# A change to a kernel

A Trainium2 kernel in raw Bass. Each change is traced through the code before it is run; then its result is given, and at the end why.

## The inputs

From the reference program:

~~~python
D_MODEL = 1024
BATCH = 1
SEQ = 512
DEPTH = 2
DEC_BATCH = 8
DEC_SEQ = 8
PAST_LEN = 1024
PAGE_SIZE = 128
N_A = DEPTH // 2
N_B = DEPTH - N_A
DN_HEADS = 6
DN_DK = 128
DN_DV = 128
DN_CONV = 4
DN_CHUNK = 64
DN_QKV = DN_HEADS * (2 * DN_DK + DN_DV)
DN_WIDTH = DN_HEADS * DN_DV
SB_HEADS = 12
SB_DH = 64
SB_WIDTH = SB_HEADS * SB_DH
SB_BIAS_INIT = -9.0
Q_BLOCK = 128
N_MEM = 256
MEM_HEADS = 4
MEM_DH = 64
MEM_WIDTH = MEM_HEADS * MEM_DH
D_FF = 2816
FFN_CONV = 3
EPS = 1e-6
A_DN_COLS = DN_QKV + DN_WIDTH + 2 * DN_HEADS
A_IN_COLS = A_DN_COLS + MEM_WIDTH
A_MIX = DN_WIDTH + MEM_WIDTH
B_IN_COLS = SB_WIDTH + MEM_WIDTH
B_MIX = SB_WIDTH + MEM_WIDTH
kernel_name = "yoco_deltanet_stickbreaking_decoder_step"
~~~

The reference program's inputs, by name, type and shape:

~~~text
x_prompt: float32 [1, 512, 1024]
x_sample: float32 [8, 8, 1024]
mem_prompt: float32 [1, 256, 1024]
cache_k: float32 [80, 128, 12, 64]
cache_v: float32 [80, 128, 12, 64]
page_table: int32 [8, 8]
cache_mem_k: float32 [2, 8, 256, 4, 64]
cache_mem_v: float32 [2, 8, 256, 4, 64]
state_dn: float32 [1, 8, 6, 128, 128]
state_dn_conv: float32 [1, 8, 3, 2304]
state_ffn_conv: float32 [2, 8, 2, 5632]
norm_mix_pre: float32 [2, 1024]
norm_mix_post: float32 [2, 1024]
norm_ffn_pre: float32 [2, 1024]
norm_ffn_post: float32 [2, 1024]
w_in_a: float32 [1, 1024, 3340]
w_out_a: float32 [1, 1024, 1024]
dn_conv_w: float32 [1, 4, 2304]
dn_a_log: float32 [1, 6]
dn_dt_bias: float32 [1, 6]
dn_o_gain: float32 [1, 128]
kv_norm: float32 [1024]
w_kv: float32 [1024, 1536]
w_in_b: float32 [1, 1024, 1024]
w_out_b: float32 [1, 1024, 1024]
sb_bias: float32 [1, 12]
mem_norm: float32 [2, 1024]
w_mem_kv: float32 [2, 1024, 512]
ffn_w_up: float32 [2, 1024, 5632]
ffn_conv_w: float32 [2, 3, 5632]
ffn_conv_b: float32 [2, 5632]
ffn_w_down: float32 [2, 2816, 1024]
~~~

## The kernel

This version passes the check below. Parts that the changes do not touch are left out, as marked.

~~~python
from contextlib import ExitStack
import numpy as np
import concourse.bass as bass
from concourse import mybir
from concourse.alu_op_type import AluOpType as ALU
ACT = mybir.ActivationFunctionType
F32 = mybir.dt.float32
F32R = mybir.dt.float32r
I32 = mybir.dt.int32
AX_X = mybir.AxisListType.X
P = 128
D_MODEL = 1024
KD = D_MODEL // P
SEQ = 512
DEC_B, DEC_T = 8, 8
NS = DEC_B * DEC_T
NT = SEQ + NS
# ... lines 18 to 20 left out
DN_TAPS, FF_TAPS = 4, 3
# ... lines 22 to 26 left out
PAGES = 8
NC = PAGES + 1
QC = 2 * DEC_T
ZW = PAGES * P + NS
# ... lines 31 to 42 left out
class Steps:
    def __init__(self, sem, names):
        self.sem, self.names, self.n, self.next = sem, names, len(names), 0
    def mark(self, name):
        assert self.names[self.next % self.n] == name, (name, self.names[self.next % self.n])
        self.next += 1
        return 1
    def at(self, name, turn=0):
        return (turn + 1) * self.n + self.names.index(name) + 1
    def skip(self, eng, turn, *names):
        for name in names:
            self.mark(name)
        before = self.at(names[0], turn) - 1
        if before:
            eng.wait_ge(self.sem, before)
        eng.sem_inc(self.sem, len(names))
SETS = 6
# ... lines 60 to 62 left out
def constants():
# ... lines 64 to 71 left out
    row, col = np.arange(P)[:, None, None], np.arange(NS)[None, None, :]
    batch = np.array([[2 * block_of(k, r // 32)[0] + r % 32 // 16 for k in range(SETS)] for r in range(P)])[:, :, None]
# ... lines 74 to 80 left out
UNITS = dict(UNIT_PLAN)
# ... lines 82 to 101 left out
def build(nc, d):
    with ExitStack() as ctx:
# ... lines 104 to 107 left out
        PB = ctx.enter_context(nc.psum_tensor("PB", [P, 8, 512], F32))
        hT = sb("hT", P, KD, NT)
        at = nc.sbuf_base
# ... lines 111 to 140 left out
        pages = sb("pages", 1, DEC_B * PAGES, dt=I32)
        ones, ident = common[:, 0:P], common[:, P:2 * P]
# ... lines 143 to 146 left out
        strict8 = pconst[:, P + SEQ:P + SEQ + SETS * NS]
        pick = pconst[:, P + SEQ + SETS * NS:P + SEQ + SETS * NS + 2 * SB_H].rearrange("p (k h) -> p k h", k=2)
        CSB = P + SEQ + SETS * NS + 2 * SB_H
# ... lines 150 to 242 left out
        mask4 = small[0:NS, 44:48]
        vmask = [a[0:NS, :, :].rearrange("p h n -> p (h n)")[:, 0:512].rearrange("p (b n) -> p b n", b=4)
# ... lines 245 to 248 left out
        def bank(b, rows=P, T=P):
            return PB[0:rows, b, 0:3 * P].rearrange("p (h n) -> p h n", h=3)[:, :, 0:T]
        def steps(prefix, table):
            return {e: Steps(sem(f"{prefix}_{e}"), names.split()) for e, names in table.items()}
        def dn_table(n, sample):
# ... lines 254 to 263 left out
            if sample:
                pe += "sv0 sv1 nt0 nt1 o0 o1 sa0 sb0 sa1 sb1 os0 os1 "
                pe += " ".join(f"sa{h} sb{h}" for h in range(2, DN_H))
            else:
                pe += "vn0 vn1 o0 o1 s0 s1 os0 os1"
# ... lines 269 to 287 left out
            return dict(pe=pe, act=act, dve=dve, pool=pool)
        dn_p = steps("dn", dn_table(LEVELS, False))
        dn_s = steps("dns", dn_table(LEVELS_S, True))
# ... lines 291 to 314 left out
        def act_rstd(act, dst, b, lo, n):
            return nc.scalar.activation(dst[:, lo:lo + n], PB[:, 4 + b, 0:n], ACT.Ln, bias=epsc, scale=1.0 / D_MODEL)
# ... lines 317 to 341 left out
        def act_mem_value(act, dst, bank_):
            for t in range(2):
                last = nc.scalar.activation(dst(t), PB[:, bank_, t * P:(t + 1) * P], ACT.Copy, scale=rcm[:, t:t + 1])
# ... lines 345 to 369 left out
        def act_scaled(act, name, k, m, dst, part=None):
            g = GAINS.index(name)
            for b in range(2) if part is None else (part,):
                last = nc.scalar.activation(dst[:, k, PART[b]], PB[:, 2 * b + m, 0:HALF], ACT.Copy, scale=gains[:, g, k:k + 1])
# ... lines 374 to 407 left out
        def act_x_of(act, name, c):
            _, h, _ = PLACE[name]
            nc.scalar.activation(h[:, c, :], hT[:, c, :], ACT.Copy,
# ... lines 411 to 425 left out
        def act_pre(act, name, after, b, c):
# ... lines 427 to 430 left out
            nc.scalar.activation(h[:, c, PART[b]], hT[:, c, PART[b]], ACT.Copy,
# ... lines 432 to 504 left out
        def act_hi(act, name, i, k, first=0):
# ... lines 506 to 509 left out
            nc.scalar.activation(wparts[:, 0, k, :], ring[:, k, :], ACT.Copy).then_inc(hi_ready, 1)
# ... lines 511 to 520 left out
        def act_xhi(act, name, ready, chunks=None):
            x, h, _ = PLACE[name]
            for c in chunks or range(dict(XSPLIT)[name]):
                ready(c)
                nc.scalar.activation(h[:, hi_at(name, c), :], x[:, c, :], ACT.Copy).then_inc(xhi, 1)
        def hi_at(name, c):
            return hi_row[c] if name.startswith("down") else c
        def x_lo(eng, ops, name, chunks=None):
            x, h, lo = PLACE[name]
            for c in chunks or range(dict(XSPLIT)[name]):
# ... lines 531 to 623 left out
        def pe_split(pe, name, pairs=None, end=None, between=None):
# ... lines 625 to 631 left out
            def turn_v(i, k, first=False):
# ... lines 633 to 635 left out
                for t in range(NCH + 1):
                    m = P if t < NCH else NS
                    last = nc.tensor.transpose(PB[0:m, 6 + t // NCH, t % NCH * P:(t % NCH + 1) * P],
                                               vstage[k][:, t * P:t * P + m], ident)
# ... lines 640 to 727 left out
        def act_conv(act):
            cb, u0, wts = conv_base["in_a"], UNIT0["in_a"], dnw
            with act.Fori(0, QKV // 2) as i:
                for k in range(2):
# ... lines 732 to 736 left out
                    nc.scalar.activation(acc[:, k, 0:SEQ], rawp[:, k, 0:SEQ], ACT.Copy, scale=w)
                    nc.scalar.activation(acc[:, k, SEQ:NT].rearrange("p (b t) -> p b t", b=DEC_B), raws[:, k, :, 0:DEC_T],
                                         ACT.Copy, scale=w).then_inc(tapped, 1)
# ... lines 740 to 747 left out
        def act_ffn(act, layer, ahead):
            name = f"up{layer}"
            u0, cb, wts = UNIT0[name], conv_base[name], ffw[:, layer, :, :]
            def turn(i):
                for k in range(2):
# ... lines 753 to 757 left out
                    nc.scalar.activation(acc[:, k, 0:SEQ], rawp[:, k, 0:SEQ], ACT.Copy, scale=w)
                    nc.scalar.activation(acc[:, k, SEQ:NT].rearrange("p (b t) -> p b t", b=DEC_B), raws[:, k, :, 0:DEC_T],
                                         ACT.Copy, scale=w).then_inc(tapped, 1)
                act.wait_ge(conv_done, 2 * i + (cb + 3))
                nc.scalar.activation(gate, acc[:, 0, :], ACT.Gelu_apprx_tanh,
                                     bias=scalar_of(wts, 2 * i, FF_TAPS)).then_inc(gated, 2)
# ... lines 764 to 855 left out
        TILES = [(P, 0, NCH), (NS, NCH, NCH + 1)]
        baP = PB[:, 6, 0:(NCH + 1) * 2 * DN_H].rearrange("p (t x) -> p t x", x=2 * DN_H)
        rcP = [PB[:, 7, t * P:(t + 1) * P] for t in range(NCH)] + [PB[:, 6, P:2 * P]]
        row_factor = [PB[:, 7, 0:NCH * P:P], PB[0:NS, 6, P:P + 1]]
# ... lines 860 to 868 left out
        def pe_turn_tokens(pe):
            pe.wait_ge(ba_out, 1)
            for t in range(NCH + 1):
                m = min(P, NT - t * P)
                nc.tensor.transpose(baP[0:m, t, :], ba_rows[:, t * P:t * P + m], ident[0:2 * DN_H, 0:2 * DN_H])
                last = nc.tensor.transpose(rcP[t][0:m, :], rstd_in[:, t * P:t * P + m], ident)
# ... lines 875 to 889 left out
        def act_tokens(act):
# ... lines 891 to 899 left out
            for m, a, b in TILES:
                last = nc.scalar.activation(tX[0:m, a:b, :], tX[0:m, a:b, :], ACT.Ln, bias=onec[0:m, :])
# ... lines 902 to 973 left out
        def dn_pe(pe, s, c, before, levels, T, sample):
# ... lines 975 to 1007 left out
            def kt(g):
                wait("act", f"eg{g}")
                for h in range(3):
                    last = nc.tensor.transpose(bank(6 + g, T, P)[:, h, :], kn[:, 3 * g + h, 0:T], ident)
                last.then_inc(S_, mark(f"kt{g}"))
            def vt(g):
                wait("pool", "vst")
                wait("dve", f"lb{g}")
                for h in range(3):
                    last = nc.tensor.transpose(bank(4 + g, T, P)[:, h, :], vst[:, 3 * g + h, 0:T], ident)
                last.then_inc(S_, mark(f"vt{g}"))
            def t0(g):
                wait("dve", f"tt0{g}")
                for h in range(3):
                    last = nc.tensor.transpose(bank(2 * g, T, T)[:, h, :], TT[0:T, 3 * g + h, 0:T], ident[0:T, 0:T])
                last.then_inc(S_, mark(f"t0{g}"))
            for step, g in ((kk, 0), (kq, 0), (kk, 1), (kt, 0), (kt, 1), (kq, 1), (vt, 0), (t0, 0), (vt, 1), (t0, 1)):
                step(g)
            for l in range(1, levels):
                if l > 1:
                    wait("pool", f"bt{l}")
                for g in G:
                    if l == 1:
                        wait("pool", f"bt1_{g}")
                        wait("act", f"t0{g}")
# ... lines 1033 to 1103 left out
            for g in G:
                wait("act", f"nt{g}")
                pe.wait_ge(mem_out, NCH + 4 + g)
                for h in range(3):
                    last = nc.tensor.transpose(bank(2 + g, T, P)[:, h, :], Tm[:, 3 * g + h, T:], ident)
                last.then_inc(S_, mark(f"nt{g}"))
            for g in G:
                wait("act", f"vn{g}")
                nc.tensor.matmul(bank(4 + g, P, T), ident, heads(Tm, g, P, T), start=True, stop=False)
# ... lines 1113 to 1129 left out
        def dn_act(act, s, c, before, levels, T, sample, cols):
# ... lines 1131 to 1140 left out
            for g in G:
                f = factors[:, :, 3 * g:3 * g + 3, 0:T]
                wait("pe", f"ss{g}")
                nc.scalar.activation(f, PB[:, 2 * g:2 * g + 2, 0:3 * P].rearrange("p a (h n) -> p a h n", h=3)[:, :, :, 0:T], ACT.Ln,
                                     bias=epsc).then_inc(S_, mark(f"l{g}"))
# ... lines 1146 to 1152 left out
            for g in G:
                wait("pe", f"t0{g}")
                nc.scalar.activation(heads(Tm, g, T, T), bank(2 * g, T, T), ACT.Copy).then_inc(S_, mark(f"t0{g}"))
            for l in range(1, levels):
                for g in G:
                    wait("pe", f"m{l}_{g}")
                    nc.scalar.activation(heads(M1, g, T, T), bank(g, T, T), ACT.Copy).then_inc(S_, mark(f"m{l}_{g}"))
            if not sample:
                for g in G:
                    wait("pe", f"wt{g}")
                    nc.scalar.activation(heads(WTn, g, P, T), bank(g, P, T), ACT.Copy, scale=-1.0).then_inc(S_, mark(f"wt{g}"))
                for g in G:
                    wait("pe", f"vn{g}")
                    nc.scalar.activation(heads(vnew, g, T, P), bank(2 + g, T, P), ACT.Copy).then_inc(S_, mark(f"vn{g}"))
            else:
                for g in G:
                    wait("pe", f"wt{g}")
                    nc.scalar.activation(qdec[:, 3 * g:3 * g + 3, T:], bank(g, P, T), ACT.Copy,
                                         scale=-1.0).then_inc(S_, mark(f"wt{g}"))
                for g in G:
                    wait("pe", f"sv{g}")
                    nc.scalar.activation(heads(Tm, g), bank(4 + g), ACT.Copy).then_inc(S_, mark(f"nt{g}"))
# ... lines 1175 to 1177 left out
                for g in G:
                    wait("pe", f"nt{g}")
                    nc.scalar.activation(heads(vnew, g, T, P), bank(2 + g, T, P), ACT.Copy).then_inc(S_, mark(f"vn{g}"))
# ... lines 1181 to 1183 left out
            for g in G:
                wait("pe", f"os{g}")
                nc.scalar.activation(heads(ro, g, P, T), bank(2 + g if sample else g, P, T), ACT.Ln, bias=epsc,
# ... lines 1187 to 1190 left out
        def dn_dve(dve, s, c, before, levels, T, sample, cols, out):
# ... lines 1192 to 1215 left out
            def tt0(g):
                wait("pool", f"bt0_{g}")
                nc.vector.tensor_tensor(heads(TT, g, T, T), ident[0:T, 0:T].unsqueeze(1).to_broadcast([T, 3, T]),
# ... lines 1219 to 1222 left out
            def at(g):
                wait("pe", f"kq{g}")
                nc.vector.tensor_tensor(heads(gamT, g, T, T), bank(2 * g + 1, T, T), heads(gamT, g, T, T), ALU.mult).then_inc(S_, mark(f"at{g}"))
# ... lines 1226 to 1289 left out
        def dn_pool(pool, s, c, before, levels, T, sample, vcols):
# ... lines 1291 to 1304 left out
            a, b = six(ident[0:T, 0:T], 0)
# ... lines 1306 to 1339 left out
        def dn_run(eng, e, fn, extra, after=lambda i, value: None):
# ... lines 1341 to 1347 left out
            fn(eng, dn_s, NCH, (dn_p, NCH - 1), LEVELS_S, NS, True, *extra(NCH))
# ... lines 1349 to 1374 left out
        def pe_mem(pe, layer):
# ... lines 1376 to 1395 left out
            def turn(t):
# ... lines 1397 to 1399 left out
                for x in range(8 if t < NCH else 4):
                    last = nc.tensor.transpose(PB[:, 4 + x // 4, (x % 4) * P:(x % 4 + 1) * P],
                                               prob[t % 2][:, x // 2, (x % 2) * P:(x % 2 + 1) * P], ident)
# ... lines 1403 to 1415 left out
            def sample_mixed():
# ... lines 1417 to 1426 left out
                for x in range(4):
                    last = nc.tensor.transpose(PB[:, 6, x * P:(x + 1) * P], prob[0][:, 2 + x // 2, x % 2 * P:(x % 2 + 1) * P],
                                               ident)
# ... lines 1430 to 1447 left out
        def act_mem(act, layer):
            def exped(t):
                act.wait_ge(m_maxed, nth(layer, t))
                if t >= 2:
                    act.wait_ge(m_turned, nth(layer, t - 2))
                for h in range(4 if t < NCH else 2):
                    src = (PB[:, 2 * (t % 2) + h // 2, (h % 2) * N_MEM:(h % 2 + 1) * N_MEM] if t < NCH
                           else PB[:, h, 0:N_MEM])
                    last = nc.scalar.activation(prob[t % 2][:, h, :], src, ACT.Exp, bias=vmax[t % 2][:, h:h + 1],
                                                accum_out=vsum[t % 2][:, h:h + 1])
                last.then_inc(m_exped, 1)
            def copied(t):
                act.wait_ge(m_turned, nth(layer, t))
                if t >= 2:
                    act.wait_ge(m_mixed, nth(layer, t - 2))
                if t < NCH:
                    nc.scalar.activation(probT[t % 2][:, :, :], PB[:, 4:6, :].rearrange("p a (x t) -> p (a x) t", t=P),
                                         ACT.Copy).then_inc(m_copied, 1)
                else:
                    nc.scalar.activation(probT[0][:, 0:4, :], PB[:, 4, :].rearrange("p (x t) -> p x t", x=4),
                                         ACT.Copy).then_inc(m_copied, 1)
            def put(t):
                act.wait_ge(m_mixed, nth(layer, t))
                nc.scalar.activation(mixT[:, 6:8, t * P:(t + 1) * P],
                                     PB[:, 6 + t % 2, 0:2 * P].rearrange("p (f t) -> p f t", f=2), ACT.Copy).then_inc(m_out, 1)
            exped(0)
            exped(1)
            for t in range(NCH):
                copied(t)
                if t:
                    put(t - 1)
                if t + 2 <= NCH:
                    exped(t + 2)
            copied(NCH)
            put(NCH - 1)
            act.wait_ge(m_mixed, nth(layer, NCH))
            nc.scalar.activation(prob[0][:, 2:4, :], PB[:, 2:4, 0:N_MEM], ACT.Copy).then_inc(m_moved, 1)
            act.wait_ge(m_back, layer + 1)
            for e in range(2):
                for f in range(MEMC):
                    h = 2 * f + e
                    src = PB[64 * e:64 * e + 64, 6, :].rearrange("p (g f b x) -> p g f b x", g=2, f=MEMC, b=4)
                    last = nc.scalar.activation(
                        mixT[64 * e:64 * e + 64, 6 + f, SEQ:NT].rearrange("p (g b t) -> p g b t", g=2, b=4),
                        src[:, :, f, :, 8 * h:8 * h + 8], ACT.Copy)
            last.then_inc(m_out, 1)
        def dve_mem(dve, layer):
            def maxed(t):
                dve.wait_ge(m_scored, nth(layer, t))
                if t >= 2:
                    dve.wait_ge(m_exped, nth(layer, t - 2))
                if t < NCH:
                    nc.vector.tensor_reduce(vmax[t % 2], PB[:, 2 * (t % 2):2 * (t % 2) + 2, :].rearrange("p a (e m) -> p (a e) m", e=2),
                                            AX_X, ALU.max, negate=True).then_inc(m_maxed, 1)
                else:
                    nc.vector.tensor_reduce(vmax[0][:, 0:2], PB[:, 0:2, 0:N_MEM], AX_X, ALU.max, negate=True).then_inc(m_maxed, 1)
            def scaled(t):
                n = 4 if t < NCH else 2
                dve.wait_ge(m_exped, nth(layer, t))
                nc.vector.reciprocal(vrec[t % 2][:, 0:n], vsum[t % 2][:, 0:n]).then_inc(dv.sem, dv.inc())
                dve.wait_ge(dv.sem, dv.value)
                nc.vector.tensor_tensor(prob[t % 2][:, 0:n, :], prob[t % 2][:, 0:n, :],
                                        vrec[t % 2][:, 0:n].unsqueeze(2).to_broadcast([P, n, N_MEM]),
                                        ALU.mult).then_inc(m_scaled, 1)
            maxed(0)
            maxed(1)
            for t in range(NCH + 1):
                scaled(t)
                if t + 2 <= NCH:
                    maxed(t + 2)
        def pool_mem(pool, layer):
            if layer:
                for e in range(2):
                    nc.gpsimd.tensor_copy(qblk[64 * e:64 * e + 64, :, :, 8 * e:8 * e + 8],
                                          mixT[64 * e:64 * e + 64, 0:SBC, SEQ:NT].rearrange("p c (b t) -> p c b t", b=DEC_B))
            for h in range(4):
                e = h % 2
                last = nc.gpsimd.tensor_copy(qmblk[64 * e:64 * e + 64, h // 2, :, 8 * h:8 * h + 8],
                                             mq[64 * e:64 * e + 64, h // 2, SEQ:NT].rearrange("p (b t) -> p b t", b=DEC_B))
            last.then_inc(m_asked, 1)
            pool.wait_ge(m_asked, layer + 1)
# ... lines 1529 to 1535 stand in the diff
        sP = [stats[:, 0:1280], stats[:, 1280:2560]]
        col_in_bank = [0, 0, 0, 384]
        GROUPS = [(0,), (1, 3), (2,)]
        FILLS = [f"c{e}{i}" for e in range(2) for i in range(3)] + [f"z{i}" for i in range(6)] + ["v"]
        PAST = PAGES * P
        zS, sS = membuf[:, 0:ZW], membuf[:, ZW:2 * ZW]
        wT = membuf[:, 2 * ZW:2 * ZW + NC * P].rearrange("p (c r) -> p c r", c=NC)
        oS = membuf[:, 3328:3328 + 2 * P]
        qz = big[:, 12288:12288 + DEC_B * SBC * 32].rearrange("p (b f x) -> p b f x", b=DEC_B, f=SBC)
        SLOTS, GRAN = 6, 2048
        page_in = [[sem(f"{q}page_in{i}") for i in range(SLOTS)] for q in ("sp_", "pool_")]
        page_used = sem("page_used")
        q_ready, bias_ready = sem("q_ready"), sem("bias_ready")
        grans = [("k", 0, x % 2, x // 2) for x in range(4)]
        for k in range(SETS):
            if k + 1 < SETS:
                grans += [("k", k + 1, x % 2, x // 2) for x in range(4)]
            grans += [("v", k, x // 2, x % 2) for x in range(4)]
        gran_no = {g: n for n, g in enumerate(grans)}
        gran_pages = [8 if g[1] % 3 == 1 else 4 for g in grans]
        def narrow(n):
            return int(grans[n][1] % 3 == 1)
        def slot(n):
            return big[:, n % SLOTS * GRAN:(n % SLOTS + 1) * GRAN]
        def landed(n):
            return 16 * sum(gran_pages[m] for m in range(n % SLOTS, n + 1, SLOTS) if narrow(m) == narrow(n))
        def gran_cols(n, g):
            k = grans[n][1]
            if k % 3 == 1:
                return slot(n).rearrange("p (r c n) -> p r c n", r=2, c=4)[:, g // 2, :, g % 2 * P:(g % 2 + 1) * P]
            return slot(n).rearrange("p (c n) -> p c n", c=4)[:, :, g * P:(g + 1) * P]
        def fill_no(p, name):
            at = FILLS.index(name)
            if p == PAIRS - 1 and name == "v":
                at -= 6
            return 6 + 13 * p + at if p >= 0 else at - 6
        def filling(n):
            if n < 6:
                return -1, FILLS[6 + n]
            p, at = divmod(n - 6, 13)
            return p, "v" if p == PAIRS - 1 and at == 6 else FILLS[at]
        def bank_of(p, name):
            return fill_no(p, name) % 4
        def wait_bank(pe, p, name):
            n = fill_no(p, name) - 4
            if n < 0:
                return
            q, was = filling(n)
            if was == "v":
                pe.wait_ge(hd["act"].sem, hd["act"].at("o", q))
            else:
                pe.wait_ge(hd["dve"].sem, hd["dve"].at(was.replace("c", "d").replace("z", "e"), q))
        def region(bank_, j):
            return PB[:, bank_, col_in_bank[j]:col_in_bank[j] + SEQ - j * P]
        def zreg(a, j):
            return a[:, zoff[j]:zoff[j] + SEQ - j * P]
        def zbuf(p, e):
            return zP[2 * (p % 2) + e]
        halves_of = [slice(0, 64), slice(64, 128)]
        def pe_pair_z(pe, p):
            s = hd["pe"]
            for i, js in enumerate(GROUPS):
                for e in range(2):
                    wait_bank(pe, p - 1, f"z{2 * i + e}")
                for x, j in enumerate(js):
                    for e, half in enumerate(halves_of):
                        last = nc.tensor.matmul(region(bank_of(p - 1, f"z{2 * i + e}"), j), kvT[half, p, j * P:(j + 1) * P],
                                                mixT[half, p, j * P:SEQ], start=True, stop=True)
                        if x == len(js) - 1:
                            last.then_inc(s.sem, s.mark(f"z{2 * i + e}"))
        def pe_head_c(pe, p, e):
            s = hd["pe"]
            pe.wait_ge(hd["dve"].sem, hd["dve"].at(f"x{e}", p - 1))
            for i, js in enumerate(GROUPS):
                wait_bank(pe, p, f"c{e}{i}")
                for j in js:
                    r, behind = region(bank_of(p, f"c{e}{i}"), j), range(j + 1, NCH)
                    last = nc.tensor.matmul(r, suffix, zreg(sP[e], j), start=True, stop=not behind)
                    for jj in behind:
                        last = nc.tensor.matmul(r[:, (jj - j) * P:], ones, zreg(sP[e], jj), start=False, stop=jj == NCH - 1)
                last.then_inc(s.sem, s.mark(f"c{e}{i}"))
        def pe_pair_v(pe, p):
            s = hd["pe"]
            pe.wait_ge(hd["act"].sem, hd["act"].at("w1", p))
            wait_bank(pe, p, "v")
            for j in range(NCH):
                for e, half in enumerate(halves_of):
                    last = nc.tensor.matmul(PB[half, bank_of(p, "v"), j * P:SEQ], vtok[:, j, p * P + half.start:p * P + half.stop],
                                            zreg(zbuf(p, e), j), start=j == 0, stop=j == NCH - 1)
            last.then_inc(s.sem, s.mark("v"))
        def pe_set_z(pe, k):
            S = st["pe"]
            if k == 0:
                pe.wait_ge(q_ready, 1)
            for span in range(2):
                if k and span == 0:
                    pe.wait_ge(st["act"].sem, st["act"].at("t0", k - 1))
                if k and span == 1:
                    pe.wait_ge(st["dve"].sem, st["dve"].at("t1", k - 1))
                for bb in range(2):
                    n = gran_no["k", k, bb, span]
                    pe.wait_ge(page_in[narrow(n)][n % SLOTS], landed(n))
                    for g in range(4):
                        pair, f = block_of(k, g)
                        last = nc.tensor.matmul(PB[32 * g:32 * g + 32, 4 + span, :].rearrange("p (c n) -> p c n", c=4),
                                                qz[:, 2 * pair + bb, f, :], gran_cols(n, g), start=bb == 0, stop=bb == 1)
                    last.then_inc(page_used, 1)
            if k:
# ... lines 1644 to 1656 stand in the diff
        def pe_set_t(pe, k):
            S = st["pe"]
            pe.wait_ge(st["act"].sem, st["act"].at("xw", k))
            for u in range(2):
                for c in range(4):
# ... lines 1662 to 1668 stand in the diff
                pe.wait_ge(st["dve"].sem, st["dve"].at("t1", k))
                pe.wait_ge(st["act"].sem, st["act"].at("m", k))
            else:
                pe.wait_ge(st["act"].sem, st["act"].at("yn", k))
            for span in range(2):
                n = gran_no["v", k, bb, span]
                pe.wait_ge(page_in[narrow(n)][n % SLOTS], landed(n))
                for c in range(4):
                    for g in range(4):
                        last = nc.tensor.matmul(PB[32 * g:32 * g + 32, 6 + bb, 0:P], wT[:, 4 * span + c, 32 * g:32 * g + 32],
                                                gran_cols(n, g)[:, c, :], start=span == 0 and c == 0, stop=False)
                last.then_inc(page_used, 1)
            for g in range(4):
                f = block_of(k, g)[1]
                last = nc.tensor.matmul(PB[32 * g:32 * g + 32, 6 + bb, 0:P], wT[0:NS, PAGES, 32 * g:32 * g + 32],
                                        vnew64[0:NS, f * P:(f + 1) * P], start=False, stop=True)
# ... lines 1685 to 1691 stand in the diff
            st["pe"].skip(pe, -1, "a0", "a1")
# ... lines 1693 to 1714 stand in the diff
            act.wait_ge(hd["dve"].sem, hd["dve"].at(f"d{e}2", p))
            nc.scalar.activation(zbuf(p, e), zbuf(p, e), ACT.Exp).then_inc(s.sem, s.mark(f"w{e}"))
        def act_head_s(act, p, e):
            s = hd["act"]
            act.wait_ge(hd["dve"].sem, hd["dve"].at(f"m{e}", p - 1))
            nc.scalar.activation(sP[e], sP[e], ACT.Exp).then_inc(s.sem, s.mark(f"a{e}"))
            act.wait_ge(s.sem, s.at(f"a{e}", p - 1))
            nc.scalar.activation(sP[e], sP[e], ACT.Ln, bias=onec).then_inc(s.sem, s.mark(f"l{e}"))
        def act_pair_o(act, p):
            s = hd["act"]
            act.wait_ge(hd["pe"].sem, hd["pe"].at("v", p))
            nc.scalar.activation(mixT[:, p, 0:SEQ], PB[:, bank_of(p, "v"), :], ACT.Copy).then_inc(s.sem, s.mark("o"))
        def act_set_t(act, k):
            S = st["act"]
            act.wait_ge(st["pe"].sem, st["pe"].at("t0", k))
# ... lines 1730 to 1736 stand in the diff
            pair, f0 = block_of(k, 0)
            for e in range(2):
                half = slice(64 * e, 64 * e + 64)
                for bb in range(2):
                    x = 16 * bb + 8 * e
                    src = PB[half, 6, (2 + bb) * P:(3 + bb) * P]
                    if k % 3 == 1:
                        dst = mixT[half, f0:f0 + 2, SEQ:NT].rearrange("p f (r b t) -> p r b f t", b=2, t=DEC_T)[
                            :, pair:pair + 2, bb, :, :]
                        src = src.rearrange("p (r f x) -> p r f x", r=2, x=32)[:, :, :, x:x + DEC_T]
                    else:
                        dst = mixT[half, 0:4, SEQ + (2 * pair + bb) * DEC_T:SEQ + (2 * pair + bb + 1) * DEC_T]
                        src = src.rearrange("p (f x) -> p f x", x=32)[:, :, x:x + DEC_T]
                    last = nc.scalar.activation(dst, src, ACT.Copy)
            last.then_inc(S.sem, S.mark("m"))
        def act_set_y(act, k):
            S = st["act"]
            bias = sbias[:, k % 3 % 2:k % 3 % 2 + 1]
            for span in range(2):
                act.wait_ge(page_used, gran_no["k", k, 1, span] + 1)
# ... lines 1757 to 1763 stand in the diff
            nc.scalar.activation(sS, sS, ACT.Exp).then_inc(S.sem, S.mark("xe"))
            act.wait_ge(S.sem, S.at("xe", k - 1))
            nc.scalar.activation(sS, sS, ACT.Ln, bias=onec).then_inc(S.sem, S.mark("xl"))
        def act_set_w(act, k):
            S = st["act"]
            act.wait_ge(st["dve"].sem, st["dve"].at("d", k))
            nc.scalar.activation(zS, zS, ACT.Exp).then_inc(S.sem, S.mark("xw"))
        def act_set_o(act, k, bb):
            S = st["act"]
            act.wait_ge(st["pe"].sem, st["pe"].at(f"a{bb}", k))
# ... lines 1774 to 1813 stand in the diff
            for i, js in enumerate(GROUPS):
                dve.wait_ge(hd["pe"].sem, hd["pe"].at(f"c{e}{i}", p))
                for j in js:
                    z = zreg(zbuf(p, e), j)
                    last = nc.vector.tensor_tensor(z, z, region(bank_of(p, f"c{e}{i}"), j), ALU.subtract)
                last.then_inc(s.sem, s.mark(f"d{e}{i}"))
        def dve_pair_z(dve, p):
            s = hd["dve"]
            if p >= 2:
                dve.wait_ge(hd["pe"].sem, hd["pe"].at("v", p - 2))
            if p == 1:
                dve.wait_ge(stored, 2 * 16)
            for i, js in enumerate(GROUPS):
                for e in range(2):
                    dve.wait_ge(hd["pe"].sem, hd["pe"].at(f"z{2 * i + e}", p - 1))
                    h = 2 * p + e
                    for j in js:
                        last = nc.vector.scalar_tensor_tensor(out=zreg(zbuf(p, e), j), in0=region(bank_of(p - 1, f"z{2 * i + e}"), j),
                                                              scalar=biash[:, h:h + 1], in1=strict[:, 0:SEQ - j * P],
                                                              op0=ALU.add, op1=ALU.add)
                    last.then_inc(s.sem, s.mark(f"e{2 * i + e}"))
        def dve_head_m(dve, p, e):
            s = hd["dve"]
            dve.wait_ge(s.sem, s.at(f"e{4 + e}", p - 1))
            nc.vector.tensor_scalar(sP[e], zbuf(p, e), 40.0, None, ALU.min).then_inc(s.sem, s.mark(f"m{e}"))
        def dve_head_s(dve, p, e):
            s = hd["dve"]
            dve.wait_ge(hd["act"].sem, hd["act"].at(f"l{e}", p - 1))
            nc.vector.tensor_tensor(sP[e], sP[e], zbuf(p, e), ALU.max).then_inc(s.sem, s.mark(f"x{e}"))
        def dve_set_t(dve, k):
            S = st["dve"]
            dve.wait_ge(st["pe"].sem, st["pe"].at("t1", k))
            nc.vector.tensor_copy(wT[:, 4:8, :], PB[:, 5, :].rearrange("p (c r) -> p c r", c=4)).then_inc(S.sem, S.mark("t1"))
        def dve_set_k(dve, k):
            S = st["dve"]
            dve.wait_ge(st["act"].sem, st["act"].at("yn", k - 1))
            nc.vector.tensor_tensor(zS[:, PAST:ZW], zS[:, PAST:ZW], strict8[:, k * NS:(k + 1) * NS],
                                    ALU.add).then_inc(S.sem, S.mark("k"))
            dve.wait_ge(S.sem, S.at("k", k - 1))
            nc.vector.tensor_scalar(sS, zS, 40.0, None, ALU.min).then_inc(S.sem, S.mark("n"))
        def dve_set_s(dve, k):
            S = st["dve"]
            dve.wait_ge(st["act"].sem, st["act"].at("xl", k - 1))
            nc.vector.tensor_tensor(sS, sS, zS, ALU.max).then_inc(S.sem, S.mark("s"))
        def dve_set_c(dve, k):
            S = st["dve"]
            dve.wait_ge(S.sem, S.at("s", k - 1))
            back = sS[:, ::-1]
            nc.vector.tensor_tensor_scan(back, back, back, 0.0, ALU.add, ALU.max).then_inc(S.sem, S.mark("c"))
        def dve_set_d(dve, k):
            S = st["dve"]
            dve.wait_ge(S.sem, S.at("c", k - 1))
            nc.vector.tensor_tensor(zS, zS, sS, ALU.subtract).then_inc(S.sem, S.mark("d"))
        def dve_sb(dve):
            nc.vector.tensor_tensor(pick, pick, biash[:, :].unsqueeze(1).to_broadcast([P, 2, SB_H]),
                                    ALU.mult).then_inc(dv.sem, dv.inc())
            dve.wait_ge(dv.sem, dv.value)
            nc.vector.tensor_reduce(sbias[:, :], pick, AX_X, ALU.add).then_inc(bias_ready, 1)
            hd["dve"].skip(dve, -1, "d00", "d01", "d02", "d10", "d11", "d12")
            st["dve"].skip(dve, -1, "d", "t1")
            dve_set_k(dve, 0)
            dve_pair_z(dve, 0)
            dve_head_m(dve, 0, 0)
            dve_head_m(dve, 0, 1)
            dve_set_s(dve, 0)
            dve_head_s(dve, 0, 0)
            dve_set_c(dve, 0)
            dve_head_s(dve, 0, 1)
            dve_set_d(dve, 0)
            for p in range(PAIRS):
                dve_head_d(dve, p, 0)
                if p:
                    dve_set_d(dve, p)
                dve_head_d(dve, p, 1)
                dve_set_t(dve, p)
                if p + 1 < PAIRS:
                    dve_pair_z(dve, p + 1)
                    dve_head_m(dve, p + 1, 0)
                    dve_head_m(dve, p + 1, 1)
                    dve_head_s(dve, p + 1, 0)
# ... lines 1894 to 1897 left out
        def page_loader(eng):
# ... lines 1899 to 1901 left out
            def keep_pages(*pairs):
                for at in [a for a in page_at if a // (2 * PAGES) not in pairs]:
                    del page_at[at]
                for pair in pairs:
                    for at in range(2 * pair * PAGES, 2 * (pair + 1) * PAGES):
                        if at not in page_at:
                            page_at[at] = page_number(at)
            def page_loads(n):
# ... lines 1910 to 1916 left out
                for x in range(gran_pages[n]):
                    at = (2 * (pair + x // 4) + bb) * PAGES + 4 * span + x % 4
# ... lines 1919 to 1944 left out
        def dve_v(dve, u):
# ... lines 1946 to 1948 left out
            nc.vector.tensor_copy(vnew64[0:NS, col], PB[0:NS, 7, 0:P]).then_inc(v_read, 1)
# ... lines 1950 to 1981 left out
        def _(pe):
# ... lines 1983 to 1988 left out
            for t in range(2):
                last = nc.tensor.transpose(PB[:, 6, t * P:(t + 1) * P], rstd[:, t * P:(t + 1) * P], ident)
# ... lines 1991 to 2012 left out
        def _(act):
# ... lines 2014 to 2036 left out
            for layer in range(2):
                if layer:
# ... lines 2039 to 2042 left out
                    act.wait_ge(hd["act"].sem, hd["act"].at("o", PAIRS - 1))
                    act.wait_ge(st["act"].sem, st["act"].at("m", SETS))
# ... lines 2045 to 2050 left out
                def gated_chunk(c):
                    y0 = 1 + conv_base[f"up{layer}"] // 2
                    act.wait_ge(y_ready, y0 + (c + 1 if c < 18 else FF))
# ... lines 2054 to 2161 left out
        def _(sp):
# ... lines 2163 to 2250 left out
            sp.dma_start(d["o_vs"], vnew64[0:NS, :]).then_inc(kv_stored, 16)
# ... lines 2252 to 2277 left out
def kernel(**inputs):
# ... lines 2279 to 2309 left out
    arrays = {
        "xT": A(np.concatenate([x["x_prompt"].reshape(SEQ, -1), x["x_sample"].reshape(NS, -1)]).T.reshape(nu, P, NT)),
# ... lines 2312 to 2331 left out
    outs = {"o_y": (nu, P, NT), "o_dns_p": (P, DN_H, P), "o_dns_s": (DN_H, P, DEC_B, P),
            "o_dnconv": (P, QKV * (DEC_B + 1) * (DN_TAPS - 1)), "o_ffconv": (2, P, 2 * FF * (DEC_B + 1) * (FF_TAPS - 1)),
            "o_k": (P, SBC, NT), "o_v": (P, NCH, SBC * P), "o_vs": (NS, SBC * P), "o_mkv": (P, 2 * 2 * 2 * N_MEM)}
# ... lines 2335 to 2357 left out
~~~

## The check

Each version is built for the chip and then run in the instruction-level simulator with its race detector on. The run must end, and the outputs must be finite and agree with the reference within bounds. A version can fail by a data race, a semaphore race, a deadlock, NaN or inf, wrong values, a read of memory that it has not written, or a refusal by the build. The simulator fills memory that was never written with NaN and refuses most reads of bytes that still belong to an earlier tile. The race detector takes semaphore waits and drains, with what follows from them, as order. Queue order serves between TensorE's matmuls and transposes, except in the row-tile case below; on another engine it does not order a compute instruction's write after an earlier compute instruction's read, whatever the distance. It also counts as data races, when nothing orders them, two engines on one PSUM bank and 32-partition quadrant, reads included; two matmuls from different row tiles of one tiling mode into one bank and quadrant; and two Pool instructions in which different Q7 cores both read or both write the same 16 partitions, the cores being counted from each operand's start partition. A wait on an engine's compute instruction covers its earlier compute instructions. Most reads of SBUF or PSUM bytes last written under another tensor's name are refused, padding included.

## Change 1, to the kernel above

~~~diff
--- before.py
+++ after.py
@@ -1529,7 +1529,7 @@
         PAIRS = SB_H // 2
         hd = steps("hd", dict(pe="c00 c01 c02 c10 c11 c12 z0 z1 z2 z3 z4 z5 v", act="w0 w1 a0 l0 a1 l1 o",
                               dve="d00 d01 d02 d10 d11 d12 e0 e1 e2 e3 e4 e5 m0 m1 x0 x1"))
-        st = steps("st", dict(pe="r t0 t1 t2 zn a0 a1", act="xw t0 t2 m y0 y1 yn xe xl o0 o1", dve="d t1 k n s c"))
+        st = steps("st", dict(pe="t0 t1 t2 r zn a0 a1", act="xw o0 o1 t0 t2 m y0 y1 yn xe xl", dve="d t1 k n s c"))
         zoff = [0, 512, 896, 1152]
         zP = [xs_[:, 0:1280], xs_[:, 1280:2560], xs_[:, 2560:3840],
               mkv[:, :, :, :, :].rearrange("p l w c n -> p (l w c n)")[:, 0:1280]]
@@ -1644,13 +1644,14 @@
                 pe.wait_ge(st["act"].sem, st["act"].at("t2", k - 1))
             for g in range(4):
                 pair, f = block_of(k, g)
-                last = nc.tensor.matmul(PB[32 * g:32 * g + 32, 7, 0:NS],
+                last = nc.tensor.matmul(PB[32 * g:32 * g + 32, 7, 2 * P:2 * P + NS],
                                         qblk[:, f, 2 * pair:2 * pair + 2, :].rearrange("p b x -> p (b x)"),
                                         kvT[:, f, SEQ:NT], start=True, stop=True)
             last.then_inc(S.sem, S.mark("zn"))
         def pe_set_r(pe, k):
             S = st["pe"]
-            pe.wait_ge(st["act"].sem, st["act"].at("o1", k))
+            pe.wait_ge(st["act"].sem, st["act"].at("o1", k + 1))
+            pe.wait_ge(st["act"].sem, st["act"].at("t2", k + 1))
             for bb in range(2):
                 last = nc.tensor.transpose(PB[:, 6, (2 + bb) * P:(3 + bb) * P], oS[:, bb * P:(bb + 1) * P], ident)
             last.then_inc(S.sem, S.mark("r"))
@@ -1662,7 +1663,8 @@
                     last = nc.tensor.transpose(PB[:, 4 + u, c * P:(c + 1) * P], zS[:, (4 * u + c) * P:(4 * u + c + 1) * P],
                                                ident)
                 last.then_inc(S.sem, S.mark(f"t{u}"))
-            nc.tensor.transpose(PB[0:NS, 7, 0:P], zS[:, PAST:ZW], ident).then_inc(S.sem, S.mark("t2"))
+            pe.wait_ge(st["act"].sem, st["act"].at("o0", k))
+            nc.tensor.transpose(PB[0:NS, 6, P:2 * P], zS[:, PAST:ZW], ident).then_inc(S.sem, S.mark("t2"))
         def pe_set_a(pe, k, bb):
             S = st["pe"]
             if bb == 0:
@@ -1685,7 +1687,7 @@
             last.then_inc(S.sem, S.mark(f"a{bb}"))
         def pe_sb(pe):
             hd["pe"].skip(pe, -1, "c00", "c01", "c02", "c10", "c11", "c12")
-            st["pe"].skip(pe, -1, "r", "t0", "t1", "t2")
+            st["pe"].skip(pe, -1, "t0", "t1", "t2", "r")
             pe_set_z(pe, 0)
             pe_pair_z(pe, 0)
             hd["pe"].skip(pe, -1, "v")
@@ -1693,22 +1695,27 @@
             for p in range(PAIRS):
                 pe_head_c(pe, p, 0)
                 if p:
+                    pe_set_a(pe, p - 1, 0)
+                pe_head_c(pe, p, 1)
+                if p:
                     pe_set_a(pe, p - 1, 1)
-                pe_head_c(pe, p, 1)
+                pe_set_t(pe, p)
+                if p + 1 < PAIRS:
+                    pe_pair_z(pe, p + 1)
+                else:
+                    hd["pe"].skip(pe, p, "z0", "z1", "z2", "z3", "z4", "z5")
                 if p:
                     pe_set_r(pe, p - 1)
                 else:
                     st["pe"].skip(pe, 0, "r")
-                pe_set_t(pe, p)
+                pe_pair_v(pe, p)
                 if p + 1 < PAIRS:
-                    pe_pair_z(pe, p + 1)
                     pe_set_z(pe, p + 1)
                 else:
-                    hd["pe"].skip(pe, p, "z0", "z1", "z2", "z3", "z4", "z5")
                     st["pe"].skip(pe, p, "zn")
-                pe_pair_v(pe, p)
-                pe_set_a(pe, p, 0)
+            pe_set_a(pe, SETS - 1, 0)
             pe_set_a(pe, SETS - 1, 1)
+            st["pe"].skip(pe, SETS, "t0", "t1", "t2")
             pe_set_r(pe, SETS - 1)
         def act_head_w(act, p, e):
             s = hd["act"]
@@ -1730,7 +1737,7 @@
             nc.scalar.activation(wT[:, 0:4, :], PB[:, 4, :].rearrange("p (c r) -> p c r", c=4),
                                  ACT.Copy).then_inc(S.sem, S.mark("t0"))
             act.wait_ge(st["pe"].sem, st["pe"].at("t2", k))
-            nc.scalar.activation(wT[0:NS, PAGES, :], PB[0:NS, 7, 0:P], ACT.Copy).then_inc(S.sem, S.mark("t2"))
+            nc.scalar.activation(wT[0:NS, PAGES, :], PB[0:NS, 6, P:2 * P], ACT.Copy).then_inc(S.sem, S.mark("t2"))
         def act_set_m(act, k):
             S = st["act"]
             act.wait_ge(st["pe"].sem, st["pe"].at("r", k + 1))
@@ -1757,7 +1764,7 @@
                 nc.scalar.activation(zS[:, 512 * span:512 * span + 512], PB[:, 4 + span, :], ACT.Identity,
                                      bias=bias).then_inc(S.sem, S.mark(f"y{span}"))
             act.wait_ge(st["pe"].sem, st["pe"].at("zn", k - 1))
-            nc.scalar.activation(zS[:, PAST:ZW], PB[:, 7, 0:NS], ACT.Identity, bias=bias).then_inc(S.sem, S.mark("yn"))
+            nc.scalar.activation(zS[:, PAST:ZW], PB[:, 7, 2 * P:2 * P + NS], ACT.Identity, bias=bias).then_inc(S.sem, S.mark("yn"))
         def act_set_s(act, k):
             S = st["act"]
             act.wait_ge(st["dve"].sem, st["dve"].at("n", k - 1))
@@ -1774,40 +1781,44 @@
             nc.scalar.activation(oS[:, bb * P:(bb + 1) * P], PB[:, 6 + bb, 0:P], ACT.Copy).then_inc(S.sem, S.mark(f"o{bb}"))
         def act_sb(act):
             hd["act"].skip(act, -1, "w0", "w1")
-            st["act"].skip(act, -1, "xw", "t0", "t2", "m")
+            st["act"].skip(act, -1, "xw", "o0", "o1", "t0", "t2", "m")
             act.wait_ge(bias_ready, 1)
             act_set_y(act, 0)
             act_set_s(act, 0)
             act_head_s(act, 0, 0)
             act_head_s(act, 0, 1)
             hd["act"].skip(act, -1, "o")
-            st["act"].skip(act, -1, "o0", "o1")
             for p in range(PAIRS):
                 more = p + 1 < PAIRS
                 if p == 0:
                     act_set_w(act, 0)
+                    st["act"].skip(act, 0, "o0", "o1")
                 act_head_w(act, p, 0)
                 if p:
+                    act_set_w(act, p)
+                    act_set_o(act, p - 1, 0)
                     act_set_o(act, p - 1, 1)
-                    act_set_w(act, p)
                 act_head_w(act, p, 1)
                 act_set_t(act, p)
+                if more:
+                    act_head_s(act, p + 1, 0)
                 if p:
                     act_set_m(act, p - 1)
                 else:
                     st["act"].skip(act, 0, "m")
                 if more:
-                    act_head_s(act, p + 1, 0)
+                    act_head_s(act, p + 1, 1)
+                    act_pair_o(act, p)
                     act_set_y(act, p + 1)
-                    act_head_s(act, p + 1, 1)
                     act_set_s(act, p + 1)
                 else:
                     hd["act"].skip(act, p, "a0", "l0", "a1", "l1")
                     st["act"].skip(act, p, "y0", "y1", "yn", "xe", "xl")
-                act_pair_o(act, p)
-                act_set_o(act, p, 0)
+                    act_pair_o(act, p)
+            st["act"].skip(act, SETS, "xw")
+            act_set_o(act, SETS - 1, 0)
             act_set_o(act, SETS - 1, 1)
-            st["act"].skip(act, SETS, "xw", "t0", "t2")
+            st["act"].skip(act, SETS, "t0", "t2")
             act_set_m(act, SETS - 1)
         def dve_head_d(dve, p, e):
             s = hd["dve"]
~~~

### Trace

1. Hunks in order.
 - `steps("st", ...)`: PE order becomes `t0 t1 t2 r zn a0 a1` (7 marks), ACT order `xw o0 o1 t0 t2 m y0 y1 yn xe xl` (11).
 - `pe_set_z`: the zn product moves in bank 7 from columns 0:64 to 256:320.
 - `pe_set_r`: waits for ACT `o1` and `t2`, both at turn k+1.
 - `pe_set_t`: new wait for `o0` at k; t2 transpose moves from bank 7 columns 0:128 to bank 6 columns 128:256.
 - `pe_sb`: skips and call order change; a0 of set p-1 moves into pass p, z(p+1) moves after v(p).
 - `act_set_t`, `act_set_y`: read the new columns.
 - `act_sb`: set_o calls, head_s, pair_o and set_y reordered; skips changed.

2. PE marks by hand. Turn -1: skip t0 t1 t2 r (4), zn by `pe_set_z(pe, 0)`, skip a0 a1: 7. p=0: t0 t1 t2, skip r, zn of set 1. p=1: a0 a1 of set 0 (turn 0), t0 t1 t2 of set 1, r of set 0 (turn 1), zn of set 2. p=5: a0 a1 of set 4, t's of set 5, r of set 4, skip zn (waits 42+5-1=46, which is r at turn 5). Tail: a0 a1 of set 5 reach 49, skip at turn 6 waits 49, r is 53. No name assertion fires.

3. ACT marks. Turn -1: six skipped, y0 y1 yn, xe xl: 11. p=0: xw, skip o0 o1 (waits 12 = xw), t0 t2, skip m, then y's and x's of set 1. p=1: xw, o0 o1 of set 0 at turn 1, t0 t2, m of set 0, y's, x's. p=5 skips y0..xl after m of set 4. Tail: skip xw, o0 o1 of set 5, skip t0 t2, m at turn 6, matching `at("m", SETS)`. So `act_set_o(k)` marks turn k+1, and `at("o1", k + 1)` in `pe_set_r` names set k. The hd marks: w0 w1 a0 l0 a1 l1 o per pass; pair_o still follows l1, also at p=5 after the skip.

4. Bank 6 now holds a0 (0:128), t2 (128:256) and r (256:512). The Trainium skill (PSUM page) says two engines on one bank and quadrant collide whatever the columns. Does each PE write wait for the previous ACT read?
 - a0(k) waits `at("m", k)`, behind t2 of turn k, so both earlier reads are over.
 - t2(k+1) waits `at("o0", k+1)`, the read of a0(k).
 - r(k) waits `at("t2", k+1)`.
 - a0(k+1) waits m at k+1, which reads r(k).
 In the other direction, ACT's o0 waits for PE a0, and PE's next bank-6 write waits for o0. The tail r(5) waits o1 at turn 6, covering o0. Closed by the new pair of waits.

5. Bank 7: a1 (0:128) and zn (256:320).
 - zn of set k+1 waits `at("t2", k)`. o1 stands before t2 in the new table, so the read of a1(k-1) is covered. With k=1: zn(2) waits t2 turn 1, behind o1 of set 0.
 - a1(k) waits `at("yn", k)`, the read of zn(k+1).
 The last a1(5) meets the skipped yn of turn 5. Width: 256+64=320 of 512, within the bank.

6. Does a start flag destroy live sums? The skill's PSUM page says first_mm clears bits, not data, over bank × quadrants. Each `pe_set_a` call runs its group from start to stop with no foreign matmul in bank 6+bb between, so a later t2 or zn clears only bits of finished groups. t2 is a K=128 transpose into partitions 0:64, as the zS operand gives; it follows the a0 matmuls after the o0 wait.

7. First use of bank 6 is now t2(0) rather than a0(0). Could an earlier reader be active? `pe_set_t` waits xw at 0, and ACT reaches it behind its mem reads of bank 6; xw itself waits DVE `d` at 0, so earlier DVE reads are covered as well. zn(0) uses the same bank and has the same preceding waits as before; only columns differ, and the conflict rule goes by bank.

8. Banks 4 and 5. z(p+1) waits t0 and DVE t1 at p; t(p) waits xw at p, behind y0 and y1 of set p. Both directions hold after the moves.

9. SBUF buffers.
 - wT: ACT t0(k) and t2(k) and DVE t1(k) each wait for PE t's of set k, issued after a1(k-1), the last reader.
 - zS: y0 of set p+1 waits page_used from z(p+1), which PE runs after t0 t1 t2 of set p have read zS.
 - oS (3328:3584, past wT's end at 2176+1152=3328): o0(k) is behind m(k-1), which waited PE r(k-1), the previous reader.
 - sS: DVE `n` of p+1 is behind yn, behind xw, behind DVE `d` of p.
 - mixT: pair_o waits PE v(p), behind the z matmuls that read column block p.

10. Granule order. The list is k0, k1, v0, k2, v1, k3, ... v4, v5. PE now runs z0, z1, a(0), z2, a(1), z3, ..., z5, a(4), a(5), bb outer and span inner in a, span outer and bb inner in z. Same sequence, so `page_used` thresholds and `landed(n)` keep their meaning, and slot reuse cannot block a needed earlier granule.

11. Deadlock, a middle pass p=2.
 - PE c0x(2); a0(1) waits DVE t1 and ACT m of turn 1, both made in pass 1. c1x(2) waits DVE x1 of turn 1 and, for c10, ACT o of pair 1: pass 1. a1(1) waits yn turn 1, pass 1.
 - ACT w0 waits d02; xw waits DVE d(2), which follows head_d(2,0); o0, o1 wait a0(1), a1(1). a1 follows c12 on PE, and c12 needs only DVE d01 of pair 2, not ACT's w1. Then w1 waits d12.
 - PE t(2) waits xw and o0, both free of w1. pair_z(3): z4 takes z0's bank and waits DVE e0, which follows DVE set_t(2), waiting PE t1(2), already issued.
 - ACT head_s(3,0) waits DVE m0; m(1) waits PE r(1), which waits o1 and t2 of turn 2, issued earlier on ACT. head_s(3,1) waits m1.
 - PE v(2) waits w1 and DVE e2; pair_o waits v(2); z(3) then frees y's, and yn frees DVE set_k(3).
 No cycle.

12. Could DVE's four left-out lines after `dve_head_s(dve, p + 1, 0)` form one? They are not printed. The table leaves k, n, s, c of p+1 and x1. x1 needs ACT l1, whose only DVE wait is m1, already issued; k needs yn, which needs l1, v and z, none needing x1 or k. xe needs n and s needs xl, the same way in either interleaving. Each legal order drains.

13. Ends. p=0: t2(0) waits o0 at 0, supplied by `skip(act, 0, "o0", "o1")` straight after set_w(0), ahead of w0. p=5: PE skips z's, r(4), v(5), skip zn; ACT m(4), skips, pair_o(5), skip xw, o0(5) waits a0(5). a0(5) waits m at 5, already made. PE r(5) waits t2 at turn 6, a skip before ACT waits for r. It drains.

14. Weighing: mark order, bank ownership, SBUF reuse, granule order and wait cycles all close. The riskiest new access is the t2 transpose into bank 6 beside a0 and r; `pe.wait_ge(st["act"].sem, st["act"].at("o0", k))` and the added `at("t2", k + 1)` close it. The residue is the left-out DVE lines and hidden earlier phases. The forecast is a pass.

Verdict before the run: it passes the check (chance of passing: 92 in 100).

### Result

The version passed the check. It also gave the right result on a Trainium2 chip.

## Why change 1 passed

A near version failed with a data race:

~~~text
PsumBankConflict: PSUM bank conflict (core 0): Activation READ(PB) and the earlier PE WRITE(PB) both use PSUM bank 7, partitions 0-31, and nothing orders them: the earlier instruction is PE instruction #7284 and engine Activation is only synchronized with PE instructions through #7275.
Prior Instruction I-4190 :  PE Matmult out=[dt.float32@PB_set+3712:[[4096, 64], [1, 128]]] in=[dt.float32@common_set+128:[[256, 128], [1, 128]], dt.float32@membuf_set+1024:[[4096, 128], [1, 64]]] start_tensor_calc=True stop_tensor_calc=True is_transpose=True tile_size=(128, 64) tile_position=(0, 0)  update:S[st_pe]++1
[cut]
~~~

From that version to this one:

~~~diff
--- before.py
+++ after.py
@@ -1652,4 +1652,5 @@
             S = st["pe"]
             pe.wait_ge(st["act"].sem, st["act"].at("o1", k + 1))
+            pe.wait_ge(st["act"].sem, st["act"].at("t2", k + 1))
             for bb in range(2):
                 last = nc.tensor.transpose(PB[:, 6, (2 + bb) * P:(3 + bb) * P], oS[:, bb * P:(bb + 1) * P], ident)
@@ -1663,5 +1664,6 @@
                                                ident)
                 last.then_inc(S.sem, S.mark(f"t{u}"))
-            nc.tensor.transpose(PB[0:NS, 7, P:2 * P], zS[:, PAST:ZW], ident).then_inc(S.sem, S.mark("t2"))
+            pe.wait_ge(st["act"].sem, st["act"].at("o0", k))
+            nc.tensor.transpose(PB[0:NS, 6, P:2 * P], zS[:, PAST:ZW], ident).then_inc(S.sem, S.mark("t2"))
         def pe_set_a(pe, k, bb):
             S = st["pe"]
@@ -1736,5 +1738,5 @@
                                  ACT.Copy).then_inc(S.sem, S.mark("t0"))
             act.wait_ge(st["pe"].sem, st["pe"].at("t2", k))
-            nc.scalar.activation(wT[0:NS, PAGES, :], PB[0:NS, 7, P:2 * P], ACT.Copy).then_inc(S.sem, S.mark("t2"))
+            nc.scalar.activation(wT[0:NS, PAGES, :], PB[0:NS, 6, P:2 * P], ACT.Copy).then_inc(S.sem, S.mark("t2"))
         def act_set_m(act, k):
             S = st["act"]
~~~

The code and the checker's rule decide this. Two engines on one PSUM bank and quadrant must be ordered, whatever the columns; the PSUM page agrees. The fragile place is the t2 transpose. In the near version it follows `pe_set_a(pe, p - 1, 1)` and otherwise waits only for `xw`, which ACT issues before `act_set_o(act, p - 1, 1)` reads `PB[:, 6 + bb, 0:P]` in bank 7.

The near version put t2 in `PB[0:NS, 7, P:2 * P]`. Its offset 3712 is 7*512+128, so the write is t2. From #7275 to #7284 are nine instructions: four t0 transposes, four t1 and t2. That makes #7275 the last matmul of a1, so the Activation read is likely o1.

Here t2 goes to bank 6 behind `pe.wait_ge(st["act"].sem, st["act"].at("o0", k))`, which covers the only bank-6 read ACT may still owe. Bank 7 gets no PE write between a1 and the next zn. That zn waits `t2` at `k - 1`, behind o1 in the ACT order. Since r also writes bank 6, `at("t2", k + 1)` keeps it off ACT's read of t2, and a0 waits for `m`. Omitting either new wait from the bank-6 layout was not run.

The trace in hindsight. The forecast was right. Steps 4 and 5 decided it: the first orders a0, t2 and r in bank 6 through `o0`, `t2` and `m`; the second orders a1 and zn in bank 7, noting that o1 stands before t2. Recounted: PE marks 46, 49 and 53, the ACT turn of 11, and the end of wT at 3328. Step 7 rests on left-out lines for the bank-6 readers before the first t2, and step 12 on four left-out DVE lines; the simulator pass settles both for this build. The correct chip result is one run, reported apart from the simulator. The trace did not name the bank-7 t2 hazard that the near version shows.

To carry over. When reads on one engine are moved behind a shared wait, check for each PSUM bank whether the other engine's next write waits for that read itself or only for an earlier mark; separate columns of the bank do not help.
